# A change to a kernel

A Trainium2 kernel in raw Bass. Each change is traced through the code before it is run; then its result is given, and at the end why.

## The inputs

From the reference program:

~~~python
D_MODEL = 1024
BATCH = 1
SEQ = 256
DEPTH = 2
GRID_W = 64
CTX_LEN = 256
ROPE_THETA = 10000.0
NORM_EPS = 1e-6
SUBLN_EPS = 1e-5
LN_EPS = 1e-5
Q_BLOCK = 128
A_GROUPS = 8
A_WIDTH = D_MODEL // 2
A_GROUP_DIM = A_WIDTH // A_GROUPS
A_CHUNK = 128
B_HEADS = 4
B_HEAD_DIM = 64
B_V_DIM = 2 * B_HEAD_DIM
B_WIDTH = B_HEADS * B_V_DIM
B_QK = B_HEADS * 2 * B_HEAD_DIM
EVEN_IN = 3 * A_WIDTH + 2 * B_QK + 2 * B_WIDTH
EVEN_MIX = A_WIDTH + B_WIDTH
EVEN_SPLITS = (A_WIDTH, 2 * A_WIDTH, 3 * A_WIDTH, 3 * A_WIDTH + B_QK,
               3 * A_WIDTH + 2 * B_QK, 3 * A_WIDTH + 2 * B_QK + B_WIDTH)
C_HEADS = 8
C_NOPE = 128
C_ROPE = 64
C_V = 128
C_Q_RANK = 256
C_KV_RANK = 128
C_WIDTH = C_HEADS * C_V
ODD_IN = C_Q_RANK + C_KV_RANK + C_ROPE + C_WIDTH
ODD_SPLITS = (C_Q_RANK, C_Q_RANK + C_KV_RANK, C_Q_RANK + C_KV_RANK + C_ROPE)
N_EVEN = (DEPTH + 1) // 2
N_ODD = DEPTH // 2
F32 = jnp.float32
GLA_HEADS = 4
GLA_VW = D_MODEL // 2
GLA_DV = GLA_VW // GLA_HEADS
GLA_LORA = 16
def setup_inputs(seed=0):
    out = dict(first_inputs(seed))
    for name, value in second_inputs(seed + 1).items():
        if name != "x":
            out[name + "_2"] = value
    return out
def setup_inputs(seed=0):
    import zlib
    import numpy as np
    out = dict(_drawn_inputs(seed))
    spreads = {}
    factors = {'norm_w': 4.775,
     'ada_b': 3.534,
     'a_bs': 7.172,
     'a_ln_w': 7.886,
     'a_ln_b': 8.0,
     'b_lq1': 4.838,
     'b_lk1': 2.781,
     'b_lq2': 200.0,
     'b_lk2': 4.395,
     'b_subln_w': 6.906,
     'c_q_norm_w': 8.0,
     'c_kv_norm_w': 8.0,
     'gla_a_b_2': 4.827,
     'gla_norm_g_2': 4.761,
     'rwkv_w2_2': 8.0,
     'rwkv_a0_2': 3.099,
     'rwkv_k_k_2': 3.323,
     'rwkv_lnx_g_2': 2.803,
     'rwkv_lnx_b_2': 4.949}
    for name, (base, spread) in spreads.items():
        noise = np.random.default_rng([zlib.crc32(name.encode()), seed]).standard_normal(out[name].shape)
        drawn = base * np.exp(spread * noise) if base else spread * noise
        out[name] = __import__('jax').numpy.asarray(drawn.astype(out[name].dtype))
    for name, factor in factors.items():
        out[name] = (out[name] * factor).astype(out[name].dtype)
    return out
~~~

## The kernel

This version passes the check below. Parts that the changes do not touch are left out, as marked.

~~~python
import math
from contextlib import ExitStack, contextmanager
import numpy as np
import concourse.bass as bass
from concourse import mybir
F32 = mybir.dt.float32
F32R = mybir.dt.float32r
BF16 = mybir.dt.bfloat16
U32 = mybir.dt.uint32
ALU = mybir.AluOpType
ACT = mybir.ActivationFunctionType
AX_X = mybir.AxisListType.X
P = 128
D = 1024
KC = D // P
T = 256
TC = 512
SLOT = 2048
SLOTS = 4
WB = SLOT // KC
PARTS = 4
# ... lines 22 to 25 left out
B_H, B_D, B_V = 4, 64, 128
C_H, C_N, C_R, C_V, C_Q, C_KV = 8, 128, 64, 128, 256, 128
G_H, G_K, G_V, G_LORA, G_TAU = 4, 64, 128, 16, 16.0
R_H, R_N = 8, 64
CH = 64
S_H, S_D, I_H, I_D, TOPK = 8, 128, 8, 64, 64
# ... lines 32 to 36 left out
def axial_tables():
    t = np.arange(T)
    half = B_D // 2
# ... lines 40 to 49 left out
def constants():
    i = np.arange(P)
    tiles = lambda a: np.concatenate([a[:P], a[P:]], -1)
    parts = {
        "ident": np.eye(P),
        "ones": np.ones((P, P)),
        "headones": (i[:, None] // 64 == i[None, :] // 64) * 1.0,
        "iota": np.tile(i, (P, 1)) * 1.0,
        "iota16": np.tile(np.arange(16), (P, 1)) * 1.0,
        "headsel": (i[:, None] // 64 == np.arange(2)[None, :]) * 1.0,
        "within": np.tile((np.arange(T) % CH != 0) * 1.0, (P, 1)),
    }
    ca, sa = axial_tables()
    parts["axcos"], parts["axsin"] = tiles(ca), tiles(sa)
    c, s = rope_tables(S_D)
    parts["cosA"], parts["sinA"] = tiles(c), tiles(s)
    c, s = rope_tables(I_D)
    parts["cosI"], parts["sinI"] = tiles(c), tiles(s)
    q = np.arange(T)
    causal = (q[None, :] <= q[:, None]) * 1.0
    parts["causal"] = tiles(causal)
    parts["notcausal"] = tiles((1 - causal) * NEG)
    at, off = {}, 0
    for name, a in parts.items():
        at[name] = (off, a.shape[1])
# ... lines 75 to 89 stand in the diff
        at[name] = (off, x.shape[1])
        off += x.shape[1]
    return np.concatenate(list(parts.values()), 1).astype(np.uint32), at
CONST, CONST_AT = constants()
MASK, MASK_AT = masks()
# ... lines 95 to 108 left out
NROWS = _o
class Steps:
    def __init__(self, sem):
        self.sem, self.n = sem, 0
# ... lines 113 to 118 left out
def spread(ap, axis, n):
    a = ap.unsqueeze(axis)
    shape = list(a.shape)
    shape[axis] = n
    return a.broadcast_to(shape)
class Core:
# ... lines 125 to 127 left out
        self.nc, self.ctx, self.whole, self.d = nc, ctx, ctx, dram
        self.ident = self.sb("ident", [P, P])
        self.cols = self.sb("cols", [P, COLS2])
        self.ring = [self.sb(f"ring{s}", [P, SLOT]) for s in range(SLOTS)]
        self.bank = [ctx.enter_context(nc.psum_tensor(f"bank{b}", [P, BANK], F32)) for b in range(BANKS)]
# ... lines 133 to 151 left out
    def sb(self, name, shape, dt=F32):
        self.made[name] = self.made.get(name, 0) + 1
        if self.made[name] > 1:
            name = f"{name}_{self.made[name]}"
        return self.ctx.enter_context(self.nc.sbuf_tensor(name, shape, dt))
    @contextmanager
    def room(self):
        outer = self.ctx
        with ExitStack() as self.ctx:
            yield
        self.ctx = outer
    def sem(self, name):
        return self.whole.enter_context(self.nc.semaphore(name))
# ... lines 165 to 167 left out
    def feed(self, sync, count):
        end = min(len(self.plan), self.taken_before + count + SLOTS)
        while self.fed < end:
# ... lines 171 to 173 left out
            src, n = self.plan[b]
            dst = self.ring[b % SLOTS][:, 0:n]
            if len(src.shape) == 3:
                dst = dst.rearrange("p (k n) -> p k n", k=src.shape[1])
            sync.dma_start(dst, src).then_inc(self.landed[b % SLOTS], 16)
            self.fed += 1
    def ask_root(self, dve, x, scale, eps, src=None):
        dve.tensor_scalar(x, x if src is None else src, scale, eps, ALU.mult, ALU.add).then_inc(self.radicand, 1)
# ... lines 182 to 198 left out
class Fills:
    def __init__(self, k, owners):
        self.k, self.owners = k, owners
        self.base = k.nfilled
        self.dbase = dict(k.ndrained)
        seen = dict(self.dbase)
        self.count = []
        for o in owners:
            seen[o] += 1
            self.count.append((o, seen[o]))
        k.ndrained.update(seen)
    def bank(self, n):
        return self.k.bank[n % BANKS]
    def wait_free(self, pe, n):
        if n >= BANKS:
            owner, count = self.count[n - BANKS]
            pe.wait_ge(self.k.drained[owner], count)
    def wait_drained(self, eng, n):
        owner, count = self.count[n]
        eng.wait_ge(self.k.drained[owner], count)
    def fill(self, ins):
        ins.then_inc(self.k.filled, 1)
        self.k.nfilled += 1
    def wait_full(self, eng, n):
        eng.wait_ge(self.k.filled, self.base + n + 1)
    def drain(self, n, ins):
        ins.then_inc(self.k.drained[self.owners[n]], 1)
class Split:
# ... lines 227 to 241 left out
    def high(self, act, h):
# ... lines 243 to 245 left out
        src, n = self.source(h)
# ... lines 247 to 249 left out
        act.activation(k.hi[g % PARTS][:, 0:n], src, ACT.Copy).then_inc(k.hi_ready, 1)
    def low(self, eng, h):
# ... lines 252 to 254 left out
        src, n = self.source(h)
        eng.wait_ge(k.hi_ready, g + 1)
        eng.tensor_tensor(k.lo[g % PARTS][:, 0:n], src, k.hi[g % PARTS][:, 0:n].bitcast(F32), ALU.subtract).then_inc(k.lo_ready, 1)
    def parts(self, pe, h):
# ... lines 259 to 261 left out
        view = lambda x: x[:, 0:w * KC // PARTS].rearrange("p (c n) -> p c n", n=w)
# ... lines 263 to 277 left out
def project(k, x, tokens, widths, outs, store, owner, low_on="pool", norm=None, loads=(), beside=None):
# ... lines 279 to 281 left out
    with nc.Block() as block:
# ... lines 283 to 351 left out
        def _(sync):
            for dst, src in loads:
                sync.dma_start(dst, src).then_inc(loaded, 16)
# ... lines 355 to 357 left out
def copy(kind, eng, dst, src, func=ACT.Copy):
# ... lines 359 to 365 left out
def setup(k):
# ... lines 367 to 371 left out
    with nc.Block() as block:
# ... lines 373 to 379 left out
        def _(act):
            o = CONST_AT["ident"][0]
            act.dma_start(k.ident[:, :], d["const"][:, o:o + P]).then_inc(loaded, 16)
# ... lines 383 to 387 left out
def modulation(k, rms):
    nc = k.nc
    n = 24
    with k.room():
        cond = k.sb("silu_cond", [P, KC, 2])
        parts = k.sb("cond_parts", [P, KC, 4], F32R)
        rowed = k.sb("mod_rows", [4, n, WB])
        ready, turned = k.sem("cond_ready"), k.sem("mod_turned")
        with nc.Block() as block:
# ... lines 397 to 399 left out
            def _(act):
                k.act.step(act.activation(cond[:, :, :].rearrange("p k c -> p (k c)"), k.col("cond", 0, 16), ACT.Silu))
                k.act.settle(act)
                act.activation(parts[:, :, 0:2], cond[:, :, :], ACT.Copy).then_inc(ready, 1)
# ... lines 404 to 410 left out
            def _(pe):
                pe.wait_ge(ready, 2)
                for b in range(n):
# ... lines 414 to 417 left out
                    for part in range(PARTS):
                        hi, lo = split.parts(pe, PARTS * b + part)
                        for c in range(KC // PARTS):
                            cc = KC // PARTS * part + c
                            pe.matmul(k.bank[b % MOD_BANKS][0:4, 0:WB], parts[:, cc, :], hi[:, c, :], start=(cc == 0), stop=False,
                                      skip_group_check=True)
# ... lines 424 to 433 left out
            def _(dve):
                S = k.dve
                dve.wait_ge(ready, 1)
                dve.tensor_tensor(parts[:, :, 2:4], cond[:, :, :], parts[:, :, 0:2].bitcast(F32), ALU.subtract).then_inc(ready, 1)
                for b in range(n + 1):
# ... lines 439 to 441 left out
                    if b >= 1:
# ... lines 443 to 445 left out
                        dve.tensor_copy(rowed[:, b - 1, :], k.bank[(b - 1) % MOD_BANKS][0:4, 0:WB]).then_inc(k.drained["dve"], 1)
# ... lines 447 to 462 left out
class RmsNorm:
# ... lines 464 to 470 left out
    def sum(self, pe, c):
        pe.wait_ge(self.squared, c + 1)
        mm = pe.matmul(self.k.bank[7][:, 0:self.tokens], self.k.ones[:, :], self.work[:, c, 0:self.tokens], start=(c == 0), stop=(c == KC - 1))
        if c == KC - 1:
            mm.then_inc(self.summed, 1)
# ... lines 476 to 483 left out
    def scalar(self, act):
# ... lines 485 to 488 left out
        for c in range(KC + 1):
# ... lines 490 to 500 left out
            if c >= 1:
                k.act.settle(act, done[c - 1])
                act.activation(self.out[0][:, c - 1, 0:self.tokens], self.work[:, c - 1, 0:self.tokens], ACT.Copy).then_inc(self.rounded, 1)
# ... lines 504 to 549 left out
        k, bank = self.k, self.k.bank[7][:, 0:self.rms.tokens]
# ... lines 551 to 576 left out
class Totals:
# ... lines 578 to 596 left out
    def vector(self, dve, b):
        k, y = self.k, self.k.y
        if b < KC // 2 - 1:
            at = slice(2 * b + 2, 2 * b + 4)
# ... lines 601 to 609 left out
    per = 2 if tokens == T else 1
# ... lines 611 to 613 left out
def to_feature_major(k, jobs, name, project_next=False):
# ... lines 615 to 617 left out
    with nc.Block() as block:
        k.begin()
        ahead = Ahead(k) if project_next else None
        fills = Fills(k, ["dve" if pairs else ("act", "dve")[n % 2] for n in range(len(jobs))])
# ... lines 622 to 634 left out
        def _(act):
            if ahead:
                ahead.high(act)
            for n in range(0, len(jobs), 1 if pairs else 2):
                fills.wait_full(act, n)
                if pairs:
                    act.activation(jobs[n][1][0], views(n), ACT.Copy).then_inc(highs, 1)
# ... lines 642 to 659 left out
def rope_axial(eng, k, x, cos, sin, heads, tmp, S=None):
# ... lines 661 to 682 left out
class SpatialGating:
    def __init__(self, k, proj, wsT, row, const, mix, lam, rms):
        self.rms = rms
        self.k, self.proj, self.wsT, self.row, self.const, self.mix, self.lam = k, proj, wsT, row, const, mix, lam
# ... lines 687 to 696 left out
    def half(self, m, s):
        return self.k.bank[4 * ((SPATIAL_AT + m) % 2) + s][:, WB:2 * WB].rearrange("p (g d) -> p g d", g=4)
# ... lines 699 to 734 left out
    def gate(self, dve, m):
# ... lines 736 to 738 left out
        for s in range(2):
            ins = dve.tensor_tensor(o3[:, s, :, :], self.half(m, s), spread(self.k.col("a_bs", 4 * s, 4), 2, 64), ALU.add)
# ... lines 741 to 788 left out
    sums = k.sb("sums", [P, 3, 2])
# ... lines 790 to 913 left out
def attention(k, units, n_keys, scores_of, value_of, scale, bias_of, store, name):
# ... lines 915 to 920 left out
    sums = k.sb(f"sums_{name}", [P, 3])
# ... lines 922 to 924 left out
    bank = lambda u: k.bank[(0, 1, 6, 7)[u % 4]][:, 0:n_keys]
    with nc.Block() as block:
# ... lines 927 to 953 left out
        def _(act):
            ahead.high(act)
            for u in range(N + 2):
# ... lines 957 to 964 left out
                if u >= 2:
# ... lines 966 to 969 left out
                    act.activation(pT[:, w % 2, :], k.bank[2 + w % 2][:, 0:n_keys], ACT.Copy).then_inc(turned_out, 1)
        @block.vector
        def _(dve):
            S = k.dve
            for u in range(N + 4):
                if u < N:
# ... lines 976 to 979 left out
                    if bias_of is not None:
# ... lines 981 to 985 left out
                        src = prob[:, u % 3, :]
# ... lines 987 to 1006 left out
def odd_project(k, xn, cq, ckv, zT, norm):
# ... lines 1008 to 1011 left out
    def store(name, eng, b, i, bank):
        if b < 2:
            dst = cq[:, i, :] if b == 0 else ckv[:, i, 0:C_KV + C_R]
# ... lines 1015 to 1017 left out
def latent_norms(k, cq, ckv, row, const):
# ... lines 1019 to 1022 left out
    with nc.Block() as block:
# ... lines 1024 to 1034 left out
        def _(dve):
            S = k.dve
            jobs = [(cq[:, m, :], "q_norm") for m in range(2)] + [(ckv[:, m, 0:C_KV], "kv_norm") for m in range(4)]
# ... lines 1038 to 1055 left out
def odd_queries(k, cqT, ckvT, qnT, qr, knT, v):
    nc = k.nc
    with nc.Block() as block:
        k.begin()
        jobs = []
# ... lines 1061 to 1063 left out
        fills = Fills(k, [("act", "dve")[n % 2] for n in range(len(jobs))])
        def piece(n):
# ... lines 1066 to 1074 left out
            m, half = divmod(i, 2)
            return v[:, m, 512 * half:512 * half + 512], bank[:, :]
        @block.tensor
        def _(pe):
            for n, (kind, g, i) in enumerate(jobs):
# ... lines 1080 to 1098 left out
                else:
                    m, half = divmod(i, 2)
# ... lines 1101 to 1105 left out
        def _(act):
            for n in range(0, len(jobs), 2):
                dst, src = piece(n)
                fills.wait_full(act, n)
                fills.drain(n, act.activation(dst, src, ACT.Copy))
        @block.vector
        def _(dve):
            for n in range(1, len(jobs), 2):
                dst, src = piece(n)
                fills.wait_full(dve, n)
                fills.drain(n, dve.tensor_copy(dst, src))
# ... lines 1117 to 1136 left out
def load(k, name, pairs):
    nc = k.nc
    loaded = k.sem(f"loaded_{name}")
    with nc.Block() as block:
        k.begin()
        @block.sync
        def _(sync):
            k.feed(sync, 0)
        @block.scalar
        def _(act):
            for dst, src in pairs:
                act.dma_start(dst, src).then_inc(loaded, 16)
            act.wait_ge(loaded, 16 * len(pairs))
def first_block(k):
    nc, d = k.nc, k.d
    h = k.h
    def residual(layer):
        def update(dve, n, bank):
            for s in range(2):
                c, o, which = (n, h[:, n, s * T:s * T + T], s) if layer == 0 else (n + s, h[:, n + s, 0:T], 0)
                ins = dve.scalar_tensor_tensor(out=o, in0=bank[:, s * T:s * T + T], scalar=k.mod[:, layer, 16 + c, which:which + 1],
# ... lines 1158 to 1162 left out
    with k.room():
        rows = k.sb("rows", [P, NROWS])
        consts = k.sb("consts", [P, 2 * 128])
        wsT = k.sb("wsT", [P, A_G, P])
        row = lambda name, n=None: rows[:, ROW_AT[name][0]:ROW_AT[name][0] + (n or ROW_AT[name][1])]
# ... lines 1168 to 1173 left out
        with k.room():
# ... lines 1175 to 1177 left out
            with k.room():
# ... lines 1179 to 1185 left out
                jobs = []
# ... lines 1187 to 1193 left out
            jobs = [([mix[:, m, 512 * g + P * f:512 * g + P * f + P] for f in range(4)],
# ... lines 1195 to 1198 left out
        with k.room():
# ... lines 1200 to 1210 left out
            jobs = [([cq[:, m, P * f:P * f + P] for f in range(2)], cqT[:, :, m * P:m * P + P]) for m in range(2)]
# ... lines 1212 to 1249 left out
class LayerNorm:
# ... lines 1251 to 1257 left out
        self.before, self.chunks = k.norms, KC * k.norms
# ... lines 1259 to 1269 left out
    def scalar(self, act):
# ... lines 1271 to 1273 left out
        for c in range(KC + 1):
# ... lines 1275 to 1278 left out
            if c >= 1:
                k.act.settle(act, done[c - 1])
                act.activation(k.xh[:, c - 1, :], self.work[:, c - 1, :], ACT.Copy).then_inc(self.rounded, 1)
# ... lines 1282 to 1288 left out
    def vector(self, dve, final=False):
# ... lines 1290 to 1295 left out
        dve.wait_ge(self.summed, self.before + 1)
# ... lines 1297 to 1315 left out
def recurrent_project(k, b, loads, beside):
    whole = [("feature", [(0, P), (P, 2 * P)])]
# ... lines 1318 to 1321 left out
        both = bank[:, :].rearrange("p (a t) -> p a t", a=2)
# ... lines 1323 to 1332 left out
    project(k, (k.xh, k.xl), T, [n for _, n in RECURRENT], lambda blk: kinds[RECURRENT[blk][0]], store,
            lambda blk, i: "dve" if blk < 2 else "act", loads=loads, beside=beside)
class Preparation:
# ... lines 1336 to 1342 left out
    def tensor(self, pe, blk):
        k, b = self.k, self.b
        half = lambda bank, f: k.bank[bank][:, (f % 2) * T:(f % 2) * T + T]
# ... lines 1346 to 1369 left out
    def scalar(self, act, blk):
        k, b = self.k, self.b
        half = lambda bank, f: k.bank[bank][:, (f % 2) * T:(f % 2) * T + T]
# ... lines 1373 to 1377 left out
        if blk == 2:
            for n, (name, bias, banks) in enumerate((("la", "w0", (2, 3)), ("a", "a0", (6, 7)))):
                act.wait_ge(self.low, n + 1)
                for f in range(4):
                    act.activation(b[name][:, f, :], half(banks[f // 2], f), ACT.Sigmoid, bias=k.col(bias, f)).then_inc(self.gates, 1)
# ... lines 1383 to 1416 left out
    def vector(self, dve, blk):
# ... lines 1418 to 1452 left out
        if blk == 5:
# ... lines 1454 to 1463 left out
            for f in range(2):
                x = b["gla"][:, f, :].rearrange("p (c t) -> p c t", t=CH)
                ins = dve.tensor_tensor(b["gout"][:, f, :].rearrange("p (c t) -> p c t", t=CH), spread(x[:, :, CH - 1], 2, CH), x, ALU.subtract)
# ... lines 1467 to 1478 left out
            do(dve.tensor_tensor(A(b["rk"]), raw[:, 0:4, :], A(b["k2"]), ALU.mult))
            S.step(dve.tensor_tensor(A(b["rk"]), A(b["rk"]), spread(k.col("r_k", 0, 4), 2, T), ALU.mult))
# ... lines 1481 to 1485 left out
        if blk == 8:
# ... lines 1487 to 1497 left out
            S.step(dve.scalar_tensor_tensor(out=A(b["at"]), in0=A(kk), scalar=-1.0, in1=A(b["la"]), op0=ALU.mult, op1=ALU.mult))
# ... lines 1499 to 1503 left out
            S.step(dve.tensor_tensor(A(b["gki"]), A(b["gk"]), A(b["gneg"]), ALU.mult))
            S.step(dve.tensor_tensor(A(b["gko"]), A(b["gk"]), A(b["gout"]), ALU.mult))
def unit(m, h, heads):
    return m * heads + (h % 2) * (heads // 2) + h // 2
# ... lines 1508 to 1514 stand in the diff
    jobs = [(kind, m, g) for kind in kinds for m in range(2) for g in range(2)]
    with nc.Block() as block:
        k.begin()
        fills = Fills(k, ["dve"] * len(jobs))
        @block.gpsimd
        def _(pool):
            pool.memset(b["Z"][:, :, :], 0.0).then_inc(filled, 1)
            for name in ("LT", "MakT", "MrkT", "AT", "S"):
                pool.memset(b[name][:, :, :], 0.0).then_inc(filled, 1)
            k.pool.step(pool.memset(k.ones, 1.0))
            k.pool.settle(pool)
# ... lines 1526 to 1534 stand in the diff
            for n, ((_, left, right, _, heads), m, g) in enumerate(jobs):
# ... lines 1536 to 1543 stand in the diff
            for n, ((dst, _, _, which, heads), m, g) in enumerate(jobs):
                fills.wait_full(dve, n)
                for sem, count in zip((filled, copied), first[dst]):
                    if count:
# ... lines 1548 to 1614 stand in the diff
    rows = lambda h: slice(64 * (h % 2), 64 * (h % 2) + 64)
    half = lambda even, odd, h: k.bank[odd if h % 2 else even][:, (h // 2) * 64:(h // 2) * 64 + 64]
    parity = lambda x, q, n: x.rearrange("p (j q e) -> p j q e", q=2, e=n)[:, :, q, :]
    by_head = lambda x, n: x.rearrange("p (j e) -> p j e", e=n)
    with nc.Block() as block:
# ... lines 1620 to 1635 stand in the diff
                if c:
                    pe.wait_ge(s3_out, 3 * c)
                for h in range(8):
                    mm = pe.matmul(half(0, 1, h)[r, :], b["at"][rows(h), h // 2, t], b["Z"][rows(h), h // 2, :],
                                   start=True, stop=True)
                mm.then_inc(s1, 1)
                if c:
# ... lines 1643 to 1650 stand in the diff
                mm.then_inc(outs, 1)
                for h in range(4):
                    mm = pe.matmul(k.bank[5][rows(h), (h // 2) * P:(h // 2) * P + P], b["gkoT"][r, m, h * 64:h * 64 + 64], b["gv"][r, m, h * P:h * P + P],
                                   start=True, stop=True)
                mm.then_inc(s3, 1)
                for h in range(8):
# ... lines 1657 to 1673 stand in the diff
                pe.wait_ge(s2_out, c + 1)
                for h in range(8):
                    e = slice(h * 64, h * 64 + 64)
# ... lines 1677 to 1696 stand in the diff
                dve.wait_ge(s1, c + 1)
                for q in range(2):
                    dve.tensor_tensor(parity(R[r, :], q, 64), by_head(k.bank[q][r, 0:256], 64),
                                      parity(b["MV"][r, m, :], q, 64), ALU.add).then_inc(s1_out, 1)
                dve.wait_ge(outs, 2 * c + 1)
                S.step(dve.tensor_tensor(b["S"][:, :, :], b["S"][:, :, :], spread(b["gdec"][:, :, last], 2, P), ALU.mult))
# ... lines 1703 to 1707 left out
                dve.tensor_tensor(b["Z"][:, :, :], b["Z"][:, :, :], k.bank[3][:, 0:256].rearrange("p (f e) -> p f e", f=4),
                                  ALU.add).then_inc(s3_out, 1)
                dve.wait_ge(s3_out, 3 * c + 2)
                dve.tensor_tensor(b["Z"][:, :, :], b["Z"][:, :, :], spread(b["dec"][:, :, last], 2, 64), ALU.mult).then_inc(s3_out, 1)
                dve.wait_ge(s3_out, 3 * c + 3)
        @block.scalar
        def _(act):
            for c in range(T // CH):
                m, r = c // 2, slice(64 * (c % 2), 64 * (c % 2) + 64)
                act.wait_ge(outs, 2 * c + 1)
# ... lines 1718 to 1724 stand in the diff
                    act.activation(parity(b["y"][r, m, :], q, 64), by_head(k.bank[(2, 6)[q]][r, 0:256], 64), ACT.Copy).then_inc(outs_out, 1)
        @block.sync
        def _(sync):
            k.feed(sync, 0)
def recurrent_finish(k, b, row, mix):
    nc = k.nc
    t = b["MV"]
    ss, mean, var = k.small_f32[:, 0:8], k.small_f32[:, 8:24], k.small_f32[:, 24:40]
    go, y = b["go"], b["y"]
    flat = lambda x, n: x[:, :, :].rearrange("p m (h e) -> p (m h) e", e=n)
    gla_rms = k.sem("gla_rms")
    with nc.Block() as block:
# ... lines 1737 to 1764 left out
        def _(pool):
# ... lines 1766 to 1771 left out
            S.step(pool.tensor_tensor(mix[:, :, 0:512], go[:, :, :], b["gg"][:, :, :], ALU.mult))
# ... lines 1773 to 1784 left out
def recurrent_layer(k):
    d = k.d
    c = lambda name: d["const"][:, CONST_AT[name][0]:CONST_AT[name][0] + CONST_AT[name][1]]
    def lay(host, names):
        flat, o = host.rearrange("p a b -> p (a b)"), 0
        for name, n in names:
            b[name] = flat[:, o:o + n * T].rearrange("p (a b) -> p a b", a=n)
            o += n * T
        assert o <= flat.shape[1]
    with k.room():
# ... lines 1795 to 1801 stand in the diff
                         ("gv", [P, 2, 512]), ("gg", [P, 2, 512]), ("g", [P, 2, 512]), ("v", [P, 2, 512]),
                         ("bonus", [P, 16])):
            b[n] = k.sb(n, shape)
        mix = k.sb("mix2", [P, 2, D])
        with k.room():
            for n, f in (("gdec", 2), ("dec", 4), ("gqi", 2), ("at", 4), ("rt", 4), ("rk", 4)):
                b[n] = k.sb(n, [P, f, T])
            matrices = k.sb("matrices", [P, 6 * 16, P])
            b["AT"] = k.sb("AT", [P, 8, P])
            states = k.sb("states", [P, 2, T])
            b["Z"] = states[:, 0, :].rearrange("p (a b) -> p a b", a=4)
# ... lines 1813 to 1815 left out
            with k.room():
# ... lines 1817 to 1819 left out
                lay(matrices[:, :, :], [("raw", 12), ("shift", 12), ("gla", 2), ("gout", 2),
                                        ("a", 4), ("cum", 4), ("neg", 4), ("kk", 4), ("k2", 4)])
                lay(b["AT"][:, :, :], [("la", 4)])
                lay(states[:, :, :], [("gneg", 2)])
                lay(b["gkoT"][:, :, :], [("lshift", 2)])
                lay(mix[:, :, :], [("t1", 4), ("t2", 2), ("gz", 2)])
                lay(b["btT"][:, :, :], [("gq", 2), ("gk", 2)])
                lay(b["ktT"][:, :, :], [("gal", 1), ("wa", 1), ("gl", 1)])
                for n, rows_ in (("gal", G_LORA), ("wa", 64), ("gl", 96)):
                    b[n] = b[n][0:rows_, 0, :]
                recurrent_project(k, b, [(cpart[:, 0:P], c("headones")),
                                          (cpart[:, P:P + 2], c("headsel")), (cpart[:, P + 2:P + 2 + T], c("within")),
                                          (masks_sb[:, :], d["mask"]), (b["gla_w2"][:, :], d["gla_a_w2_2"]),
                                          (b["wa2"][0:32, :], d["rwkv_w2_2"]), (b["wa2"][32:64, :], d["rwkv_a2_2"]), (b["g2"][:, :], d["rwkv_g2_2"]),
                                          (b["mu_lora"][0:64, 0:1], d["mu_lora"][0:64, :]), (b["mu_lora"][0:96, 1:2], d["mu_lora"][64:160, :])], Preparation(k, b, const))
                jobs = []
                for m in range(2):
                    t = slice(m * P, m * P + P)
# ... lines 1838 to 1858 stand in the diff
        jobs = [([mix[:, m, 512 * g + P * f:512 * g + P * f + P] for f in range(4)],
                 tuple(x[:, 4 * g:4 * g + 4, m * P:m * P + P] for x in mixT)) for g in range(2) for m in range(2)]
        to_feature_major(k, jobs, "recurrent_mix", True)
        totals = Totals(k, "recurrent")
        project_out(k, mixT, T, to_residual(k), "recurrent", totals)
        return totals.summed
DSA_BLOCKS = [I_D + I_H] + [WB] * 2 + [2 * S_D] + [WB] * 4
def sparse_project(k, b, norm, loads, beside):
    def store(name, eng, blk, m, bank):
        if blk == 0:
            dst = b["kw"][:, m, 0:I_D + I_H]
        elif blk < 3:
            dst = b["qi"][:, m, (blk - 1) * WB:(blk - 1) * WB + WB]
        elif blk == 3:
            dst = b["kv"][:, m, :]
        else:
            dst = b["q"][:, m, (blk - 4) * WB:(blk - 4) * WB + WB]
        return copy(name, eng, dst, bank[:, 0:DSA_BLOCKS[blk]])
    project(k, (k.xh, k.xl), T, DSA_BLOCKS, lambda blk: [("token", 0), ("token", 1)], store,
            lambda blk, m: "dve" if blk < 4 else "act", norm=norm, loads=loads, beside=beside)
def rotate_halves(eng, S, x, heads, cos, sin, tmp, done):
    half = cos.shape[2]
# ... lines 1881 to 1890 left out
class KeySelection:
# ... lines 1892 to 1902 left out
    def bank(self, n):
        return self.k.bank[(2, 6, 7, 3)[n % 4]]
# ... lines 1905 to 1947 left out
    def turn_out(self, act, n, bank, dst, cols):
        act.wait_ge(self.turned, n + 1)
        src = bank[:, 0:cols]
        if len(dst.shape) == 3:
            src = src.rearrange("p (f t) -> p f t", f=dst.shape[1])
        act.activation(dst, src, ACT.Copy).then_inc(self.turned_out, 1)
# ... lines 1954 to 2005 left out
        for _ in range(TOPK // 8):
# ... lines 2007 to 2049 left out
def sparse_layer(k, totalled):
    d = k.d
    with k.room():
        b = {}
        mixT = k.sb("mixT3_hi", [P, S_H, T], F32R), k.sb("mixT3_lo", [P, S_H, T], F32R)
        with k.room():
            n0 = CONST_AT["cosA"][0]
            n1 = CONST_AT["notcausal"][0] + CONST_AT["notcausal"][1]
# ... lines 2058 to 2090 left out
STEPS = ROUND * PAIR
POOL_ROUNDS = 5
HALF_J = P_N // 2
GROUP = 4
# ... lines 2095 to 2104 left out
class Peer:
    def __init__(self, k, layer, hidden, qT, keys, iota):
# ... lines 2107 to 2117 left out
        self.half = self.scratch(512).bitcast(U32).rearrange("p (m s n) -> p m s n", m=2, s=2)
        self.pick = self.scratch(P * 16).rearrange("p (i n) -> p i n", n=16)
        self.sums = self.scratch(16).rearrange("p (m n) -> p m n", m=2)
# ... lines 2121 to 2125 left out
        at = 0
# ... lines 2127 to 2132 left out
        self.left = fold(small(2, GROUP, P), "g t i", g=2, t=GROUP)
        self.right = fold(small(2, GROUP, 3, HALF_J), "g t q j", g=2, t=GROUP, q=3)
# ... lines 2135 to 2156 left out
    def high(self, act, r, s, q):
# ... lines 2158 to 2162 left out
        act.activation(k.hi[q][:, :], k.ring[slot][:, q * PART:q * PART + PART], ACT.Copy).then_inc(k.hi_ready, 1)
# ... lines 2164 to 2194 left out
    def down_column(self, pe, r, s, j, first=False, last=False):
# ... lines 2196 to 2227 left out
    def tensor(self, pe):
        self.scores(pe)
        pe.wait_ge(self.copied, 4)
# ... lines 2231 to 2272 left out
    def hidden_high(self, act, r, n):
        act.wait_ge(self.k.consumed, r * (ROUND * PARTS) + (self.h0 + (n - 1) * 2))
        act.activation(self.hh[:, n % 2, :], self.hidden[:, bass.ds(r * (STEPS * T) + (n * T - P_N * T), T)],
                       ACT.Copy).then_inc(self.hh_ready, 1)
# ... lines 2277 to 2286 left out
    def scalar(self, act):
# ... lines 2288 to 2290 left out
        for n in range(8):
            m, g, side = n // 4, (n // 2) % 2, n % 2
            act.wait_ge(self.scored, n + 1)
            dst = self.s[:, m, :, :].rearrange("p (h c) n -> p h c n", c=2)[:, 4 * g:4 * g + 4, side, :]
            act.activation(dst, k.bank[n][:, :].rearrange("p (h n) -> p h n", h=4), ACT.Copy).then_inc(self.copied if n < 4 else self.stored, 1)
# ... lines 2296 to 2315 left out
    def select(self, dve):
        k, S = self.k, self.k.dve
        s, v16, i16, cand, best, pos, half, pick, gate = (
# ... lines 2319 to 2335 left out
        for m in range(2):
            dve.wait_ge(self.stored if m else self.copied, 4)
# ... lines 2338 to 2343 left out
            rows, cols = v16[:, m, 0:16:2, :], v16p[:, 1:16:2, :]
# ... lines 2345 to 2349 left out
            dve.tensor_tensor(gate[:, m, :, :], best[:, m, :, :], spread(best[:, m, :, 0], 2, 16), ALU.subtract).then_inc(self.shifted, 1)
# ... lines 2351 to 2365 left out
    def normalise(self, dve):
# ... lines 2367 to 2372 left out
        dve.tensor_tensor(gate, gate, spread(self.sums, 3, 16), ALU.mult).then_inc(self.picked, 1)
# ... lines 2374 to 2387 left out
    def onehots(self, dve, phase, r, n):
        g = n % 2
        at = bass.ds(r * (STEPS * GROUP) + n * GROUP, GROUP)
# ... lines 2391 to 2395 left out
        dve.tensor_tensor(hot, spread(j, 1, GROUP), spread(self.colT[:, at, :], 2, HALF_J // 2), ALU.is_equal).then_inc(self.hot_ready, 1)
        left = self.left[:, g, :, :].rearrange("p t (a c) -> p t a c", c=2)
        dve.tensor_tensor(left, spread(pairs(self.iota1[:, :]), 1, GROUP), spread(self.rowT[:, at, :], 2, P // 2), ALU.is_equal)
        dve.wait_ge(self.hot_ready, r * STEPS + (phase * HALF_J + n + 1))
        right = self.right[:, g, :, :, :].rearrange("p t q (a c) -> p t q a c", c=2)
        dve.tensor_tensor(right, spread(hot, 2, 3), spread(self.gateT[:, at, :, :], 3, HALF_J // 2), ALU.mult).then_inc(self.ready, 1)
# ... lines 2402 to 2413 left out
    def gate_pair(self, dve, phase, r, n, last=False):
# ... lines 2415 to 2504 left out
        view = lambda o, n, t=T: hidden[:, o * t:(o + n) * t].rearrange("p (a b) -> p a b", a=n)
# ... lines 2506 to 2637 left out
~~~

## The check

Each version is built for the chip and then run in the instruction-level simulator with its race detector on. The run must end, and the outputs must be finite and agree with the reference within bounds. A version can fail by a data race, a semaphore race, a deadlock, NaN or inf, wrong values, a read of memory that it has not written, or a refusal by the build. The simulator fills memory that was never written with NaN and refuses most reads of bytes that still belong to an earlier tile.

## Change 1, to the kernel above

~~~diff
--- before.py
+++ after.py
@@ -75,15 +75,14 @@
         off += a.shape[1]
     return np.concatenate(list(parts.values()), 1).astype(np.float32), at
 def masks():
-    i = np.arange(P)
-    a, b = i[:, None], i[None, :]
-    chunk = a // CH == b // CH
-    parts = {"before": chunk & (a < b), "upto": chunk & (a <= b)}
+    i = np.arange(P) % CH
+    a, b = i[:, None], i[None, 0:CH]
+    parts = {"before": a < b, "upto": a <= b}
     m = 1
     while m < CH:
         lower = (a // (2 * m) == b // (2 * m)) & ((a // m) % 2 == 1) & ((b // m) % 2 == 0)
         parts[f"join{m}"] = lower
-        parts[f"joinT{m}"] = lower.T
+        parts[f"joinT{m}"] = np.tile(lower[0:CH].T, (P // CH, 1))
         m *= 2
     at, off = {}, 0
     for name, x in parts.items():
@@ -1508,7 +1507,7 @@
 def chunk_matrices(k, b, mask):
     nc = k.nc
     filled, copied = k.sem("zeros_ready"), k.sem("first_copied")
-    first = {"LT": (2, 0), "XT": (0, 1), "X": (0, 2), "MakT": (3, 0), "MrbT": (0, 3), "MrkT": (4, 0), "AT": (5, 0)}
+    first = {"LT": (2, 0), "XT": (0, 2), "X": (0, 4), "MakT": (3, 0), "MrbT": (0, 5), "MrkT": (4, 0), "AT": (5, 0)}
     kinds = [("XT", "bt", "at", "joinT1", 8), ("LT", "bt", "at", "before", 8), ("X", "at", "bt", "join1", 8),
              ("MakT", "kt", "at", "before", 8), ("MrbT", "bt", "rt", "upto", 8), ("MrkT", "kt", "rt", "upto", 8),
              ("AT", "gki", "gqi", "upto", 4)]
@@ -1526,9 +1525,11 @@
         @block.scalar
         def _(act):
             for name in ("XT", "X"):
-                act.activation(b[name][:, :, :], spread(k.ident[:, :], 1, 16), ACT.Copy).then_inc(copied, 1)
+                for c in range(2):
+                    r = slice(CH * c, CH * c + CH)
+                    act.activation(b[name][r, :, :], spread(k.ident[r, r], 1, 16), ACT.Copy).then_inc(copied, 1)
             act.wait_ge(filled, 1)
-            zeros = b["Z"].rearrange("p a b -> p (a b)")[:, 0:P]
+            zeros = b["Z"].rearrange("p a b -> p (a b)")[:, 0:CH]
             act.activation(b["MrbT"][:, :, :], spread(zeros, 1, 16), ACT.Copy).then_inc(copied, 1)
         @block.tensor
         def _(pe):
@@ -1536,8 +1537,10 @@
                 fills.wait_free(pe, n)
                 r = slice(64 * g, 64 * g + 64)
                 for j in range(heads // 2):
-                    mm = pe.matmul(fills.bank(n)[:, j * P:j * P + P], b[left][r, j, m * P:m * P + P],
-                                   b[right][r, j, m * P:m * P + P], start=True, stop=True)
+                    for c in range(2):
+                        t = slice(m * P + CH * c, m * P + CH * c + CH)
+                        mm = pe.matmul(fills.bank(n)[CH * c:CH * c + CH, j * CH:j * CH + CH], b[left][r, j, t], b[right][r, j, t],
+                                       start=True, stop=True)
                 fills.fill(mm)
         @block.vector
         def _(dve):
@@ -1548,67 +1551,80 @@
                         dve.wait_ge(sem, count)
                 u, nu = unit(m, g, heads), heads // 2
                 fills.drain(n, dve.copy_predicated(b[dst][:, u:u + nu, :], spread(mask(which), 1, nu),
-                                                   fills.bank(n)[:, 0:nu * P].rearrange("p (u t) -> p u t", u=nu)))
+                                                   fills.bank(n)[:, 0:nu * CH].rearrange("p (u t) -> p u t", u=nu)))
         @block.sync
         def _(sync):
             k.feed(sync, 0)
-def invert(k, b, mask):
+def invert(k, b, mask, rows):
     nc = k.nc
-    W = k.sb("LX", [P, 16, P])
+    W = b["LX"]
     levels = [2 ** i for i in range(1, 6)]
-    owners = []
-    for _ in levels:
-        owners += ["act"] * 4 + ["dve"] * 8
+    last = len(levels) - 1
+    jobs = []
+    for i in range(len(levels)):
+        jobs += [("W", i, g) for g in range(2)]
+        if i == 0:
+            jobs += [("MV", 0, 0), ("MV", 0, 1), ("bonus", 0, 0)]
+        jobs += [(name, i, g) for g in range(2) for name in (("XT",) if i == last else ("X", "XT"))]
+    at = {job: n for n, job in enumerate(jobs)}
+    on_act = ("W", "MV", "bonus")
+    rows_loaded = k.sem("loaded_rows2")
     with nc.Block() as block:
         k.begin()
-        fills = Fills(k, owners)
+        fills = Fills(k, ["act" if job[0] in on_act else "dve" for job in jobs])
+        view = lambda n: fills.bank(n)[:, :].rearrange("p (u t) -> p u t", u=8)
         @block.tensor
         def _(pe):
-            n = 0
-            for i, _ in enumerate(levels):
-                for g in range(4):
-                    fills.wait_free(pe, n)
+            for n, (name, i, g) in enumerate(jobs):
+                bank = fills.bank(n)
+                fills.wait_free(pe, n)
+                if name == "W" and i:
+                    fills.wait_drained(pe, at["X", i - 1, g])
+                if name in ("X", "XT"):
+                    fills.wait_drained(pe, at["W", i, g])
                     if i:
-                        fills.wait_drained(pe, n - 12 + 4 - g + 2 * g + 1)
-                    for u in range(4 * g, 4 * g + 4):
-                        mm = pe.matmul(fills.bank(n)[:, (u % 4) * P:(u % 4) * P + P], b["LT"][:, u, :], b["X"][:, u, :], start=True, stop=True)
+                        fills.wait_drained(pe, at["XT", i - 1, g])
+                if name == "bonus":
+                    for m in range(2):
+                        for f in range(4):
+                            mm = pe.matmul(bank[:, 8 * m + 2 * f:8 * m + 2 * f + 2], b["rk"][:, f, m * P:m * P + P], b["headsel"],
+                                           start=True, stop=True)
                     fills.fill(mm)
-                    n += 1
-                for g in range(4):
-                    fills.wait_drained(pe, n - 4 - g)
-                    fills.wait_free(pe, n)
-                    for u in range(4 * g, 4 * g + 4):
-                        mm = pe.matmul(fills.bank(n)[:, (u % 4) * P:(u % 4) * P + P], b["XT"][:, u, :], W[:, u, :], start=True, stop=True)
-                    fills.fill(mm)
-                    n += 1
-                    fills.wait_free(pe, n)
-                    for u in range(4 * g, 4 * g + 4):
-                        mm = pe.matmul(fills.bank(n)[:, (u % 4) * P:(u % 4) * P + P], W[:, u, :], b["XT"][:, u, :], start=True, stop=True)
-                    fills.fill(mm)
-                    n += 1
+                    continue
+                for j in range(8):
+                    u = 8 * g + j
+                    for c in range(2):
+                        r = slice(CH * c, CH * c + CH)
+                        if name == "MV":
+                            mm = pe.matmul(bank[r, j * CH:j * CH + CH], b["MakT"][r, unit(g, j, 8), :], b["v"][r, g, j * CH:j * CH + CH],
+                                           start=True, stop=True)
+                        else:
+                            left, right = {"W": (b["LT"], b["X"]), "X": (b["XT"], W), "XT": (W, b["XT"])}[name]
+                            mm = pe.matmul(bank[r, j * CH:j * CH + CH], left[r, u, :], right[r, u, :], start=True, stop=True)
+                fills.fill(mm)
         @block.scalar
         def _(act):
-            for i, _ in enumerate(levels):
-                for g in range(4):
-                    n = 12 * i + g
+            for n, (name, i, g) in enumerate(jobs):
+                if name in on_act:
                     fills.wait_full(act, n)
-                    fills.drain(n, act.activation(W[:, 4 * g:4 * g + 4, :], fills.bank(n)[:, :].rearrange("p (u t) -> p u t", u=4), ACT.Copy))
+                    dst, src = {"W": (W[:, 8 * g:8 * g + 8, :], view(n)), "MV": (b["MV"][:, g, :], fills.bank(n)[:, :]),
+                                "bonus": (b["bonus"][:, :], fills.bank(n)[:, 0:16])}[name]
+                    fills.drain(n, act.activation(dst, src, ACT.Copy))
         @block.vector
         def _(dve):
-            for i, m in enumerate(levels):
-                for g in range(4):
-                    n = 12 * i + 4 + 2 * g
-                    fills.wait_full(dve, n + 1)
-                    for j, (name, which) in enumerate((("X", f"join{m}"), ("XT", f"joinT{m}"))):
-                        fills.drain(n + j, dve.copy_predicated(b[name][:, 4 * g:4 * g + 4, :], spread(mask(which), 1, 4),
-                                                               fills.bank(n + j)[:, :].rearrange("p (u t) -> p u t", u=4)))
+            for n, (name, i, g) in enumerate(jobs):
+                if name in ("X", "XT"):
+                    which = f"join{levels[i]}" if name == "X" else f"joinT{levels[i]}"
+                    fills.wait_full(dve, n)
+                    fills.drain(n, dve.copy_predicated(b[name][:, 8 * g:8 * g + 8, :], spread(mask(which), 1, 8), view(n)))
         @block.sync
         def _(sync):
+            sync.dma_start(*rows).then_inc(rows_loaded, 16)
             k.feed(sync, 0)
+            sync.wait_ge(rows_loaded, 16)
 def recurrences(k, b):
     nc = k.nc
     R, U = k.small_f32[:, 0:512], k.small_f32[:, 512:1024]
-    pre, pre_out = k.sem("pre_products"), k.sem("pre_drained")
     s1, s1_out, s2, s2_out = k.sem("az"), k.sem("rhs_ready"), k.sem("u_product"), k.sem("u_ready")
     s3, s3_out = k.sem("state_products"), k.sem("states_ready")
     outs, outs_out = k.sem("chunk_outputs"), k.sem("chunk_outputs_drained")
@@ -1620,16 +1636,6 @@
         k.begin()
         @block.tensor
         def _(pe):
-            for m in range(2):
-                for h in range(8):
-                    mm = pe.matmul(k.bank[m][:, h * 64:h * 64 + 64], b["MakT"][:, unit(m, h, 8), :], b["v"][:, m, h * 64:h * 64 + 64],
-                                   start=True, stop=True)
-            for m in range(2):
-                for f in range(4):
-                    mm = pe.matmul(k.bank[2][:, 8 * m + 2 * f:8 * m + 2 * f + 2], b["rk"][:, f, m * P:m * P + P], b["headsel"],
-                                   start=True, stop=True)
-            mm.then_inc(pre, 1)
-            pe.wait_ge(pre_out, 3)
             for c in range(T // CH):
                 m, r = c // 2, slice(64 * (c % 2), 64 * (c % 2) + 64)
                 t = slice(c * CH, c * CH + CH)
@@ -1643,8 +1649,9 @@
                     pe.wait_ge(outs_out, 4 * c - 2)
                 if c % 2 == 0:
                     for h in range(4):
-                        pe.matmul(k.bank[(4, 7)[h % 2]][:, (h // 2) * P:(h // 2) * P + P], b["AT"][:, unit(m, h, 4), :],
-                                  b["gv"][:, m, h * P:h * P + P], start=(h < 2), stop=False, skip_group_check=True)
+                        for q in (slice(0, CH), slice(CH, P)):
+                            pe.matmul(k.bank[(4, 7)[h % 2]][q, (h // 2) * P:(h // 2) * P + P], b["AT"][q, unit(m, h, 4), :],
+                                      b["gv"][q, m, h * P:h * P + P], start=(h < 2), stop=False, skip_group_check=True)
                 for h in range(4):
                     mm = pe.matmul(k.bank[(4, 7)[h % 2]][r, (h // 2) * P:(h // 2) * P + P], b["gqi"][rows(h), h // 2, t],
                                    b["S"][rows(h), h // 2, :], start=False, stop=(h >= 2), skip_group_check=True)
@@ -1657,17 +1664,18 @@
                     e = slice(h * 64, h * 64 + 64)
                     pe.matmul(half(3, 3, h)[rows(h), :], b["ktT"][r, m, e], b["v"][r, m, e],
                               start=(h < 2), stop=False, skip_group_check=True)
-                pe.wait_ge(s1_out, 2 * c + 4)
+                pe.wait_ge(s1_out, 2 * c + 2)
                 for h in range(8):
-                    mm = pe.matmul(k.bank[1][r, h * 64:h * 64 + 64], b["XT"][r, unit(m, h, 8), r], R[r, h * 64:h * 64 + 64],
+                    mm = pe.matmul(k.bank[1][r, h * 64:h * 64 + 64], b["XT"][r, unit(m, h, 8), :], R[r, h * 64:h * 64 + 64],
                                    start=True, stop=True)
                 mm.then_inc(s2, 1)
                 if c:
                     pe.wait_ge(outs_out, 4 * c)
                 if c % 2 == 0:
                     for h in range(8):
-                        pe.matmul(half(2, 6, h), b["MrkT"][:, unit(m, h, 8), :], b["v"][:, m, h * 64:h * 64 + 64],
-                                  start=(h < 2), stop=False, skip_group_check=True)
+                        for q in (slice(0, CH), slice(CH, P)):
+                            pe.matmul(half(2, 6, h)[q, :], b["MrkT"][q, unit(m, h, 8), :], b["v"][q, m, h * 64:h * 64 + 64],
+                                      start=(h < 2), stop=False, skip_group_check=True)
                 for h in range(8):
                     pe.matmul(half(2, 6, h)[r, :], b["rt"][rows(h), h // 2, t], b["Z"][rows(h), h // 2, :], start=False, stop=False,
                               skip_group_check=True)
@@ -1677,20 +1685,12 @@
                     mm = pe.matmul(half(3, 3, h)[rows(h), :], b["btT"][r, m, e], U[r, e], start=False, stop=(h >= 6), skip_group_check=True)
                 mm.then_inc(s3, 1)
                 for h in range(8):
-                    mm = pe.matmul(half(2, 6, h)[r, :], b["MrbT"][:, unit(m, h, 8), r], U[:, h * 64:h * 64 + 64], start=False,
+                    mm = pe.matmul(half(2, 6, h)[r, :], b["MrbT"][r, unit(m, h, 8), :], U[r, h * 64:h * 64 + 64], start=False,
                                    stop=(h >= 6), skip_group_check=True)
                 mm.then_inc(outs, 1)
         @block.vector
         def _(dve):
             S = k.dve
-            dve.memset(U[:, :], 0.0).then_inc(s1_out, 1)
-            dve.memset(R[:, :], 0.0).then_inc(s1_out, 1)
-            dve.wait_ge(s1_out, 2)
-            dve.wait_ge(pre, 1)
-            for m in range(2):
-                dve.tensor_copy(b["MV"][:, m, :], k.bank[m][:, :]).then_inc(pre_out, 1)
-            dve.tensor_copy(b["bonus"][:, :], k.bank[2][:, 0:16]).then_inc(pre_out, 1)
-            dve.wait_ge(pre_out, 3)
             for c in range(T // CH):
                 m, r = c // 2, slice(64 * (c % 2), 64 * (c % 2) + 64)
                 last = c * CH + CH - 1
@@ -1718,7 +1718,6 @@
                 for q in range(2):
                     act.activation(parity(b["go"][r, m, :], q, G_V), by_head(k.bank[(4, 7)[q]][r, 0:256], G_V), ACT.Copy).then_inc(outs_out, 1)
                 act.wait_ge(s2, c + 1)
-                act.wait_ge(s1_out, 2)
                 act.activation(U[r, :], k.bank[1][r, :], ACT.Copy).then_inc(s2_out, 1)
                 act.wait_ge(outs, 2 * c + 2)
                 for q in range(2):
@@ -1795,7 +1794,7 @@
         b = {}
         cpart = k.sb("cpart", [P, P + 2 + T])
         masks_sb = k.sb("masks", [P, MASK.shape[1]], U32)
-        mask = lambda name: masks_sb[:, MASK_AT[name][0]:MASK_AT[name][0] + P]
+        mask = lambda name: masks_sb[:, MASK_AT[name][0]:MASK_AT[name][0] + CH]
         b["headones"], b["headsel"] = cpart[:, 0:P], cpart[:, P:P + 2]
         const = lambda name: cpart[:, P + 2:P + 2 + T]
         for n, shape in (("gla_w2", [G_LORA, 256]), ("wa2", [64, 512]), ("g2", [96, 512]), ("mu_lora", [96, 2]),
@@ -1838,21 +1837,20 @@
                     jobs += [([b["raw"][:, 8 + f, t] for f in range(4)], b["v"][:, m, :]), ([b["bt"][:, f, t] for f in range(4)], b["btT"][:, m, :]),
                              ([b["kt"][:, f, t] for f in range(4)], b["ktT"][:, m, :]), ([b["gko"][:, f, t] for f in range(2)], b["gkoT"][:, m, :])]
                 to_feature_major(k, jobs, "recurrent")
-                for i, n in enumerate(("X", "XT", "LT", "MrbT", "MrkT", "MakT")):
-                    b[n] = matrices[:, 16 * i:16 * i + 16, :]
+                names = ("X", "XT", "LT", "LX", "MrbT", "MrkT", "MakT", "MV", "y", "go")
+                lay(matrices[:, :, :], [(n, 4) for n in names])
+                for n in names[0:7]:
+                    b[n] = b[n].rearrange("p a (u t) -> p (a u) t", t=CH)
+                for n in names[7:]:
+                    b[n] = b[n].rearrange("p (m a) t -> p m (a t)", m=2)
+                b["AT"] = b["AT"][:, 0:4, :].rearrange("p a (u t) -> p (a u) t", t=CH)
                 chunk_matrices(k, b, mask)
-            with k.room():
-                invert(k, b, mask)
-            lay(b["LT"], [("MV", 4), ("y", 4)])
-            lay(b["X"], [("go", 4)])
-            for n in ("MV", "go", "y"):
-                b[n] = b[n].rearrange("p (m a) t -> p m (a t)", m=2)
-            with k.room():
-                recurrences(k, b)
             n0, n1 = ROW_AT["gla_g"][0], NROWS
             rows = k.small_f32[:, 1024:1024 + n1 - n0]
             row = lambda name: rows[:, ROW_AT[name][0] - n0:ROW_AT[name][0] - n0 + ROW_AT[name][1]]
-            load(k, "rows2", [(rows, d["rows"][n0:n1].partition_broadcast(P))])
+            invert(k, b, mask, (rows, d["rows"][n0:n1].partition_broadcast(P)))
+            with k.room():
+                recurrences(k, b)
             with k.room():
                 recurrent_finish(k, b, row, mix)
         mixT = k.sb("mixT2_hi", [P, KC, T], F32R), k.sb("mixT2_lo", [P, KC, T], F32R)
~~~

### Trace

1. Hunks in order.
- `masks()`: tables shrink from [128,128] to [128,64].
- `first`: new `copied` counts for XT, X, MrbT.
- `chunk_matrices`: identity and zero copies, products and drains take 64-column units.
- `invert`: new job list, MV and bonus moved in, `W` becomes `b["LX"]`, rows DMA on sync.
- `recurrences`: pre-products and the R/U memsets go, K=64 operands for AT, MrkT, MrbT, a whole-column slice for XT, `s1_out` wait changes.
- `recurrent_layer`: mask width, layout of `matrices`, AT view, no separate `load`.

2. Masks. With `i = np.arange(P) % CH`, a is [128,1] and b is [1,64]. "before", "upto" and `join{m}` are [128,64]; `np.tile(lower[0:CH].T, (2, 1))` is [128,64] too. Partition 64+x repeats partition x, which suits both chunks. There are 2 + 12 tables, 896 columns, and `masks_sb` takes `MASK.shape[1]`. `mask` slices CH. Consistent.

3. Layout. `lay` gives ten names 4*256 = 1024 columns each, 10240 of 12288. Names 0 to 6 become [P,16,64]; MV, y and go become [P,2,512]. AT becomes `[:, 0:4, :]`, 512 columns, 8 units of 64. Does an overlaid input still live? `raw` is turned into `b["v"]` by `to_feature_major`, whose block ends earlier. at, rt, gqi and rk have their own tensors; where bt, kt and gki lie is left out. The old code covered the whole of `matrices` in the same block while reading them, and the new ranges lie inside it.

4. First copies. Scalar increments `copied` twice for XT (1, 2), twice for X (3, 4), once for MrbT (5). `first` asks 2, 4, 5. `filled` is Z=1, LT=2, MakT=3, MrkT=4, AT=5, unchanged. `k.ident[r, r]` spreads to [64,16,64], matching `b[name][r, :, :]`; zeros spreads to [128,16,64], read after `act.wait_ge(filled, 1)`. Exact.

5. Chunk products, n=0 (XT, m=0, g=0): K is partitions 0:64, c=0 writes bank partitions 0:64, c=1 writes 64:128, columns j*64. The drain reads 4*64 columns, all written on 128 partitions. For AT, nu=2 and 128 columns. The row tile is fixed per bank by g, and column tiles may share a bank. The last matmul carries `fill`; the Trainium skill's TensorE page says matmuls complete in program order. Closed.

6. `invert`, dependencies. Level 0 jobs: W0=0, W1=1, MV0=2, MV1=3, bonus=4, X0=5, XT0=6, X1=7, XT1=8. Level 1: W0=9, W1=10, X0=11, XT0=12, X1=13, XT1=14. Last level has W and XT only.
- Job 9 reads X and waits for job 5 drained. Job 11 reads XT and W, and waits for 9 and 6 drained.
- May vector overwrite X while W reads it? X(i,g) is filled only after W(i,g) drained. No.
- May vector overwrite XT while X(i,g) reads it? The write waits for the full count of the XT job, which is issued after the X job; in-order completion covers both.
- May scalar overwrite `W` early? W(1,0) is filled after jobs 5 and 6 complete. No.
- Last level: i=4 needs X of level 3, which exists; only XT is read later.
- Bank reuse: job 8 waits for job 0, job 9 for job 1, always an earlier job whose owner drains in list order. No cycle.

7. Do the products mean the same? LT[r]^T X[r] is L·X for one chunk; XT^T W is X·L·X; W^T XT is its transpose. Both were block diagonal before, so compaction loses nothing. MV for j uses `unit(g, j, 8)` with `v[r, g, j*64...]`, output columns by head, as the old bank m had. bonus writes 16 columns over all partitions and scalar reads 16. rk and headsel remain allocated.

8. Rows DMA. It writes `small_f32[:, 1024:...]`; R and U occupy 0:1024, and no printed line of `recurrences` touches beyond. Sync waits for the full 16 within the block. If `small_f32` shares bytes with something else, that is in omitted lines.

9. `recurrences`, counts. The two memsets gave `s1_out` 2, so the wait was 2c+4; now vector adds 2 per trip and the wait is 2c+2: 2 at c=0, 6 at c=2, 8 at c=3. `act.wait_ge(s1_out, 2)` only guarded the U memset. `pre` and `pre_out` go with all their waits in the printed lines. Lines 1703 to 1707 are left out and unchanged, so a wait on `s1_out` there cannot be checked.
Unwritten bytes: R is read only at `[r, ...]` after both parity adds, and U now at `[r, ...]` after `s2_out`. The U memset served only the full-K MrbT read, which has gone; R was read only at `[r, ...]` before too.

10. Flags. Bank 4 at c=0: h=0 with q=0 has start and clears quadrants 0-1; q=1 clears quadrants 2-3. h=2 has no start and overwrites its clear columns. gqi then adds at r, and at c=1 rows 64:128 add onto AT's product, whose bits stay set. Banks 7, 2 and 6 follow the same pattern. All operands start at 0 or 64 with K=64 on both sides, which is legal. The even-c starts still follow `outs_out` 4c-2 and 4c.

11. Row tiles in one bank. In `invert`, c=0 reads partitions 0:64 and writes bank rows 0:64; c=1 reads 64:128 and writes 64:128 of the same bank with nothing between. Is that a bank conflict? The Trainium skill's PSUM page quotes that different row tiles may not access one bank at the same time, while the collisions it reports measured were in one bank × quadrant. Here the two tiles write disjoint quadrants. The AT and MrkT pairs have the same shape.
Bank 7 at c=0 is closer: AT h=3, q=0 uses row tile 0 into quadrants 0-1, and gqi h=1 uses row tile 64 into the same quadrants. Between them stand AT q=1 and gqi h=0, and gqi h=0 needs the array tile that AT h=3, q=0 used. Starts are in order, which separates the streams but is no semaphore. Bank 6 has a similar pair: MrkT h=7, q=0, then rt h=1. The old kernel kept row tiles apart by head parity, so this is a real departure. Whether the check sees a conflict between writes of one in-order engine is not shown.

12. Weighing. Shapes, counts, masks, flags and lifetimes agree everywhere printed. The riskiest new access is the pair of row tiles sharing a bank in `invert`; disjoint output rows `bank[r, ...]` and in-order matmuls close it for data, though not with certainty for a strict bank rule. The forecast is a pass, with a bank conflict as the main alternative.

Verdict before the run: it passes the check (chance of passing: 73 in 100).

### Result

The version failed with a data race.

~~~text
PsumBankConflict: PSUM bank conflict (core 0): PE WRITE(bank7) and the earlier PE WRITE(bank7) both use PSUM bank 7, partitions 0-31, and nothing orders them: the earlier instruction is PE instruction #4357 and engine PE is only synchronized with PE instructions through #4342. PSUM collision: two Tensor Engine matmuls from different row tiles (stationary operands at SBUF partitions 0 and 64, tiling mode 64x64) write the same PSUM bank quadrant (partitions 0-63 and 0-63) without ordering. The PE array runs different row tiles of one tiling mode concurrently; on trn2 this is NRT error 1004 (PSUM_COLLISION) at 4 or more fp32 columns per matmul and silently wrong sums at 1-2 columns.
Prior Instruction I-9248 :  PE Matmult out=[dt.float32@bank7_set+128:[[512, 64], [1, 128]]] in=[dt.float32@gv_set+384:[[1024, 64], [1, 128]], dt.float32@AT_set+192:[[1024, 64], [1, 64]]] start_tensor_calc=False stop_tensor_calc=False tile_size=(64, 64) tile_position=(0, 0) 
Current Instruction I-9251 :  PE Matmult out=[dt.float32@bank7_set:[[512, 64], [1, 128]]] in=[dt.float32@states_set+33024:[[512, 64], [1, 128]], dt.float32@gqi_set+32768:[[512, 64], [1, 64]]] start_tensor_calc=False stop_tensor_calc=False tile_size=(64, 64) tile_position=(64, 0) 
~~~

## Trying a fix

Step 11 found it: I-9248 is `AT` at h=3, q=0 from partition 0, I-9251 is `gqi` h=1 from 64, both into bank 7, partitions 0-63. Step 11 names bank 6; rt then MrbT conflicts too, there at even c, in bank 2 at odd c. Each needs a semaphore wait.

~~~diff
--- before.py
+++ after.py
@@ -1629,4 +1629,5 @@
     s3, s3_out = k.sem("state_products"), k.sem("states_ready")
     outs, outs_out = k.sem("chunk_outputs"), k.sem("chunk_outputs_drained")
+    tiles = k.sem("row_tiles")
     rows = lambda h: slice(64 * (h % 2), 64 * (h % 2) + 64)
     half = lambda even, odd, h: k.bank[odd if h % 2 else even][:, (h // 2) * 64:(h // 2) * 64 + 64]
@@ -1651,6 +1652,8 @@
                     for h in range(4):
                         for q in (slice(0, CH), slice(CH, P)):
-                            pe.matmul(k.bank[(4, 7)[h % 2]][q, (h // 2) * P:(h // 2) * P + P], b["AT"][q, unit(m, h, 4), :],
-                                      b["gv"][q, m, h * P:h * P + P], start=(h < 2), stop=False, skip_group_check=True)
+                            mm = pe.matmul(k.bank[(4, 7)[h % 2]][q, (h // 2) * P:(h // 2) * P + P], b["AT"][q, unit(m, h, 4), :],
+                                           b["gv"][q, m, h * P:h * P + P], start=(h < 2), stop=False, skip_group_check=True)
+                    mm.then_inc(tiles, 1)
+                    pe.wait_ge(tiles, 2 * c + 1)
                 for h in range(4):
                     mm = pe.matmul(k.bank[(4, 7)[h % 2]][r, (h // 2) * P:(h // 2) * P + P], b["gqi"][rows(h), h // 2, t],
@@ -1675,9 +1678,12 @@
                     for h in range(8):
                         for q in (slice(0, CH), slice(CH, P)):
-                            pe.matmul(half(2, 6, h)[q, :], b["MrkT"][q, unit(m, h, 8), :], b["v"][q, m, h * 64:h * 64 + 64],
-                                      start=(h < 2), stop=False, skip_group_check=True)
+                            mm = pe.matmul(half(2, 6, h)[q, :], b["MrkT"][q, unit(m, h, 8), :], b["v"][q, m, h * 64:h * 64 + 64],
+                                           start=(h < 2), stop=False, skip_group_check=True)
+                    mm.then_inc(tiles, 1)
+                    pe.wait_ge(tiles, 2 * c + 2)
                 for h in range(8):
-                    pe.matmul(half(2, 6, h)[r, :], b["rt"][rows(h), h // 2, t], b["Z"][rows(h), h // 2, :], start=False, stop=False,
-                              skip_group_check=True)
+                    mm = pe.matmul(half(2, 6, h)[r, :], b["rt"][rows(h), h // 2, t], b["Z"][rows(h), h // 2, :], start=False, stop=False,
+                                   skip_group_check=True)
+                mm.then_inc(tiles, 1)
                 pe.wait_ge(s2_out, c + 1)
                 for h in range(8):
@@ -1685,4 +1691,5 @@
                     mm = pe.matmul(half(3, 3, h)[rows(h), :], b["btT"][r, m, e], U[r, e], start=False, stop=(h >= 6), skip_group_check=True)
                 mm.then_inc(s3, 1)
+                pe.wait_ge(tiles, 2 * c + 3 - c % 2)
                 for h in range(8):
                     mm = pe.matmul(half(2, 6, h)[r, :], b["MrbT"][r, unit(m, h, 8), :], U[r, h * 64:h * 64 + 64], start=False,
~~~

`tiles` orders AT before gqi, MrkT before rt and rt before MrbT. An even trip adds 3, an odd trip 1: the waits are 1, 2, 3, then 4, then 5, 6, 7, then 8, each for an increment already issued, so none can deadlock. Across trips the existing `outs_out` waits order banks 2, 4, 6 and 7. One semaphore is added where the change dropped two. The remaining risk is a later fault in the compact layout or in left-out lines. Chance of passing: 88 in 100.

The patched version passed the check.

The run confirms that ordering AT before gqi, MrkT before rt and rt before MrbT satisfies the check; the patched version was not run on a chip. It cures the fault and keeps the compact layout. No hunk was tested alone, and a run reported only the AT and gqi pair; the other two follow from the same rule. "Each needs a semaphore wait" is too strong: K=128 forms kept these writes apart before. No other printed place needs mending.

## Why change 1 failed

The deciding rule is in the message and on the Trainium skill's PSUM page: different row tiles of one tiling mode must not write one bank × quadrant without synchronisation, even at disjoint columns. Before the change the `AT`, `MrkT` and `MrbT` products were K=128 and used all rows of the array, while head parity gave each bank of the K=64 gqi and rt products a single row tile.

A chip is at risk too: the page measured error 1004 at four or more columns, and these matmuls have 128. How far this pair would overlap in time, with two matmuls between, was not run.

The trace in hindsight. Step 11 reached the exact pair and then let it go because starts are in order and the check's view "is not shown". For the chip the PSUM page answers that: it names two TensorE writes from different row tiles of one tiling mode in one bank × quadrant as a collision, left to software to synchronise. In-order start and end do not keep two streams apart, since the TensorE page shows matmuls on different row tiles starting about 4 ns apart and running concurrently.

Step 12 then called the `invert` pairs the riskiest, though those write different quadrants and the message does not name them. The patched version leaves them as they were and passes.

Step 10 checked flags and start partitions and said "legal", but no step compared the row tile of `b["MrbT"][r, ...]` with that of the preceding `rt` matmuls.

To carry over. When a K=128 matmul is split into K=64 pieces, list for each PSUM bank and quadrant the operand start partitions of all matmuls with no semaphore ordering or drain between them, adjacent or not. Two different row tiles of one tiling mode there need a semaphore ordering, direct or through another engine, or an explicit drain, or else separate banks or quadrants, whatever their columns and whatever their issue order.
